# A change to a kernel

A Trainium2 kernel in Tile. Each change is traced through the code before it is run; then its result is given, and at the end why.

## The inputs

From the reference program:

~~~python
D_MODEL = 1024
BATCH = 1
SEQ = 512
DEPTH = 1
CTX_LEN = 256
GRID_W = 64
D_MIX = D_MODEL
D_CONV = D_MIX // 2
D_RWKV = D_MIX - D_CONV
RWKV_HEAD = 64
RWKV_HEADS = D_RWKV // RWKV_HEAD
W_LORA = 64
A_LORA = 64
G_LORA = 128
N_DIR = 2
D_FF = ((8 * D_MODEL // 3 + 127) // 128) * 128
PROJ = 3 * D_CONV + 3 * D_RWKV + W_LORA + A_LORA + G_LORA
RMS_EPS = 1e-6
GN_EPS = 64e-5
DECAY_SCALE = math.exp(-0.5)
MIX_WIDTH = D_MODEL
HG_HEADS = 4
HG_DK = 128
HG_DV = 128
HG_KEY_WIDTH = HG_HEADS * HG_DK
HG_VAL_WIDTH = HG_HEADS * HG_DV
HG_CHUNK = 64
ATT_HEADS = 8
ATT_KV_HEADS = 2
ATT_GROUP = ATT_HEADS // ATT_KV_HEADS
ATT_HD = 64
ATT_Q_WIDTH = ATT_HEADS * ATT_HD
ATT_KV_WIDTH = ATT_KV_HEADS * ATT_HD
WINDOW = 128
ATT_BLOCK = 128
HG_COLS = 2 * HG_KEY_WIDTH + 2 * HG_VAL_WIDTH
ATT_COLS = ATT_Q_WIDTH + 2 * ATT_KV_WIDTH
IN_COLS = HG_COLS + ATT_COLS
D_FF_2 = 2816
CONV_W = 3
EPS = 1e-6
_drawn_inputs = setup_inputs
def setup_inputs(seed=0):
    out = dict(first_inputs(seed))
    for name, value in second_inputs(seed + 1).items():
        if name != "x":
            out[name + "_2"] = value
    return out
def setup_inputs(seed=0):
    import zlib
    import numpy as np
    out = dict(_drawn_inputs(seed))
    spreads = {}
    factors = {'ctx': 3.706,
     'c_ctx': 8.0,
     'rw_w_up': 3.573,
     'rw_k_k': 8.0,
     'rw_k_a': 5.677,
     'rw_ln_g': 3.886,
     'rw_ln_b': 8.0,
     'ffn_conv_b': 8.0,
     'b_attn_2': 3.978,
     'hg_norm_w_2': 5.973,
     'sinks_2': 8.0,
     'norm_ffn_w_2': 3.902,
     'conv_b_2': 5.795,
     'final_norm_w_2': 2.865}
    for name, (base, spread) in spreads.items():
        noise = np.random.default_rng([zlib.crc32(name.encode()), seed]).standard_normal(out[name].shape)
        drawn = base * np.exp(spread * noise) if base else spread * noise
        out[name] = __import__('jax').numpy.asarray(drawn.astype(out[name].dtype))
    for name, factor in factors.items():
        out[name] = (out[name] * factor).astype(out[name].dtype)
    return out
~~~

## The kernel

This version passes the check below. Parts that the changes do not touch are left out, as marked.

~~~python
# ... lines 1 to 5 stand in the diff
from concourse import mybir
F32 = mybir.dt.float32
F32R = mybir.dt.float32r
I32 = mybir.dt.int32
AF = mybir.ActivationFunctionType
ALU = mybir.AluOpType
AX = mybir.AxisListType
PSUM = bass.MemoryType.PSUM
P = 128
NX = 512
NC_ = 256
NT = NX + NC_
KD = 8
FF = 22
CDEC = math.exp(-0.5)
VEC = {}
# ... lines 22 to 36 left out
def lay(I):
# ... lines 38 to 76 left out
    o["whi"] = np.ascontiguousarray(g["w_in_2"][0][:, 1024:1536].reshape(4, 2, P, 512).transpose(0, 2, 1, 3))
# ... lines 78 to 97 left out
    tri = np.zeros((P, 8, P), f)
    ss, tt = np.arange(P)[:, None], np.arange(P)[None, :]
    for l in range(7):
        m = 64 >> l
        tri[:, l] = (ss // (2 * m) == tt // (2 * m)) & (ss % (2 * m) < m) & (tt % (2 * m) >= m)
    tri[:, 7] = ss == tt
# ... lines 104 to 110 stand in the diff
        if self.dbg_ is not None:
            self.dbg_(name, ap)
    def v(self, name, i=0, n=1):
        o, _ = VEC[name]
        return self.vec[:, o + i:o + i + n]
# ... lines 116 to 118 left out
    def wsplit(self, ap, kc, n, sub=None):
        nc = self.nc
        sub = sub or kc
        his, los = [], []
        for i in range(0, kc, sub):
            m = min(sub, kc - i)
            w = self.wp.tile([P, m, n], F32, tag="w", name="w", bufs=self.wbufs)
            nc.sync.dma_start(out=w, in_=ap[:, i:i + m, :])
            hi = self.wp.tile([P, m, n], F32R, tag="whi", name="whi", bufs=self.wsbufs)
            lo = self.wp.tile([P, m, n], F32R, tag="wlo", name="wlo", bufs=self.wsbufs)
            self.split(hi, lo, w)
            his.append(hi)
            los.append(lo)
        return lambda k: (his[k // sub][:, k % sub, :], los[k // sub][:, k % sub, :])
    def mm3(self, out, terms, first=True, last=True):
        nc = self.nc
        n = len(terms)
        for i, (lh, ll, rh, rl) in enumerate(terms):
            nc.tensor.matmul(out, lh, rh, start=(first and i == 0), stop=False)
            nc.tensor.matmul(out, lh, rl, start=False, stop=False)
            nc.tensor.matmul(out, ll, rh, start=False, stop=(last and i == n - 1))
    def psax(self, n=512, name="px"):
        return self.ps.tile([P, n], F32, tag="ax", name=name, bufs=self.axbufs)
    def psmm(self, n=512, name="pm"):
        return self.ps.tile([P, n], F32, tag="mm", name=name, bufs=self.mmbufs)
    def split(self, hi, lo, src):
        self.nc.scalar.activation(out=hi, in_=src, func=AF.Copy)
        self.nc.vector.tensor_tensor(out=lo, in0=src, in1=hi.bitcast(F32), op=ALU.subtract)
    def rsqrt_bc(self, acc, T, inv_n, eps, pool, tag="rs"):
        nc = self.nc
        nj = T // P
# ... lines 150 to 153 left out
        nc.vector.tensor_scalar(out=m, in0=s, scalar1=inv_n, scalar2=eps, op0=ALU.mult, op1=ALU.add)
        r = pool.tile([P, nj], F32, tag=tag + "r", name="nr", bufs=2)
        nc.gpsimd.tensor_tensor(out=r, in0=m, in1=self.mhalf[:, 0:nj], op=ALU.pow)
        d = pool.tile([P, nj, P], F32, tag=tag + "d", name="nd", bufs=1)
        nc.vector.tensor_tensor(out=d, in0=self.c("ident").unsqueeze(1).to_broadcast([P, nj, P]), in1=r.unsqueeze(2).to_broadcast([P, nj, P]), op=ALU.mult)
# ... lines 159 to 172 stand in the diff
            yield
        nc.scalar.activation(out=row, in_=pm, func=AF.Copy)
        pt = ps.tile([P, P], F32, tag=pstag, name="adat", bufs=psbufs)
        nc.tensor.transpose(pt, row, self.c("ident"))
        ab = self.v("ada_b", 4 * q, 4)
        nc.vector.tensor_tensor(out=self.mod[:, 4 * q:4 * q + 4, :], in0=pt.rearrange("p (j i) -> p j i", i=32)[:, :, 0:2], in1=ab.unsqueeze(2).to_broadcast([P, 4, 2]), op=ALU.add)
    def pool(self, es, name, **k):
        return es.enter_context(self.tc.tile_pool(name=name, bufs=1, reuse_waits="tile", **k))
    def psum(self, es, name, side="left"):
        return self.pool(es, name, space=PSUM, side=side)
    def build(self):
        tc = self.tc
        with ExitStack() as es:
            self.dr = es.enter_context(tc.tile_pool(name="dr", bufs=1, space=bass.MemoryType.DRAM))
            p0 = self.p0 = self.pool(es, "p0", side="left")
# ... lines 188 to 194 left out
            with ExitStack() as er:
                r0 = self.r0 = self.pool(er, "r0", side="left")
                self.vt = r0.tile([P, 6, 512], F32, name="vt")
                self.lin = [r0.tile([P, NT], F32R, name=f"lin{i}") for i in range(2)]
                self.sg = r0.tile([P, NX], F32, name="sg")
                self.rD, self.kD, self.kkD = [[self.dr.tile([P, n], F32, name=f"{t}D{j}") for j in range(4)] for t, n in (("r", NX), ("k", NT), ("kk", NT))]
                st = lambda p, name, shape: p.tile([P] + shape, F32, name=name)
                KB = [st(r0, f"KB0{d}", [12, 2, 64]) for d in range(2)]
                KR = [st(r0, f"KR0{d}", [1280]) for d in range(2)]
                XT0, XT1 = self.XT0, _ = st(r0, "XT0", [24, 64]), zxb[:, 5:8, :].rearrange("p a (b c) -> p (a b) c", c=64)
                self.sets = [{"KB": KB, "KR": KR, "XT": (XT0, XT1, XT0, None)[j]} for j in range(4)]
                hc = [r0.tile([P, 6, NC_], F32R, tag=f"KB1{d}", name="hc", bufs=1) for d in range(2)]
                hc.append(r0.tile([P, 5, NC_], F32R, tag="KR10", name="hc", bufs=1))
# ... lines 208 to 226 left out
    def sets1(self):
        r0 = self.r0
        KB = [r0.tile([P, 12, 2, 64], F32, tag=f"KB1{d}", name=f"KB1{d}", bufs=1) for d in range(2)]
        KR = [r0.tile([P, 1280], F32, tag=f"KR1{d}", name=f"KR1{d}", bufs=1) for d in range(2)]
        for j in (1, 3):
            self.sets[j].update(KB=KB, KR=KR)
    def t3(self, name, tag):
        return self.pp.tile([P, 780], F32, tag=tag, name=name, bufs=1)[:, 0:NT]
    def proj(self):
        nc, A, r1, p0 = self.nc, self.A, self.r1, self.p0
# ... lines 237 to 239 left out
        cc = self.pp.tile([P, KD, 2], F32, tag="bo", name="cc", bufs=2)
        nc.sync.dma_start(out=cc, in_=A["cc"])
        for k in range(KD):
            e = nc.scalar if k % 2 else nc.sync
            e.dma_start(out=xT[1][k], in_=A["cT"][:, k, :])
            e.dma_start(out=xT[0][k], in_=A["xT"][:, k, :])
        nc.scalar.dma_start(out=self.cst[:, 0:na], in_=A["cst"][:, 0:na])
        nc.scalar.dma_start(out=self.vec, in_=A["vec"])
        nc.scalar.dma_start(out=self.cst[:, na:], in_=A["cst"][:, na:])
        nc.gpsimd.memset(self.mhalf, -0.5)
        nc.gpsimd.memset(self.scz, 0.0)
        th = self.pp.tile([P, KD, 2], F32, tag="bo", name="th", bufs=2)
        nc.scalar.activation(out=th, in_=cc, func=AF.Tanh, scale=0.5)
        nc.vector.tensor_scalar(out=th, in0=th, scalar1=0.5, scalar2=0.5, op0=ALU.mult, op1=ALU.add)
        nc.vector.tensor_tensor(out=self.scz[:, :, 0:2], in0=th, in1=cc, op=ALU.mult)
        ht = [f"h{t}{k}" for k in range(KD) for t in ("hi", "lo")]
        slots = [r1.tile([P, 1, 512], F32, tag=t, name="adaw", bufs=1) for t in ht]
        k4 = lambda t: [t[:, i * 512:(i + 1) * 512].unsqueeze(1) for i in range(t.shape[1] // 512)]
        slots += [self.vt[:, i:i + 1, :] for i in range(6)]
        slots += k4(self.XT0.rearrange("p a b -> p (a b)")) + k4(self.sets[0]["KR"][0]) + k4(self.sets[0]["KR"][1])
# ... lines 260 to 266 stand in the diff
        for kc in range(KD):
            sq = self.t3("sq", "cs" if kc % 2 else "ta") if kc else acc
            for i in range(2):
                nc.scalar.activation(out=sq[:, C[i]], in_=xT[i][kc], func=AF.Square)
            if kc:
                nc.vector.tensor_tensor(out=acc, in0=acc, in1=sq, op=ALU.add)
        bcc, _ = self.rsqrt_bc(acc[:, 0:NC_], NC_, 1.0 / 1024, 1e-6, self.pp)
        bcx, _ = self.rsqrt_bc(acc[:, NC_:NT], NX, 1.0 / 1024, 1e-6, self.pp)
        for kc in range(KD):
            for i, bc in enumerate((bcx, bcc)):
                nc.vector.tensor_tensor(out=xT[i][kc], in0=xT[i][kc], in1=bc, op=ALU.mult)
        hhi = [[None] * KD, self.hc[0]]
        hlo = [[None] * KD, self.hc[1]]
        G = self.pp.tile([P, KD, 2], F32, tag="bo", name="G", bufs=2)
        for kc in range(KD):
            if kc % 4 == 0:
                ks = slice(kc, kc + 4)
                nc.vector.scalar_tensor_tensor(out=G[:, ks], in0=self.mod[:, 8 + kc:12 + kc], scalar=1.0, in1=self.v("norm1", kc, 4).unsqueeze(2).to_broadcast([P, 4, 2]), op0=ALU.add, op1=ALU.mult)
            hhi[0][kc], hlo[0][kc] = (r1.tile([P, NX], F32R, tag=f"h{t}{kc}", name="h" + t, bufs=1) for t in ("hi", "lo"))
            for i in range(2):
                g, sh = G[:, kc, i:i + 1], self.mod[:, kc, i:i + 1]
                nc.scalar.activation(out=hhi[i][kc], in_=xT[i][kc], func=AF.Identity, scale=g, bias=sh)
                nc.vector.tensor_scalar(out=xT[i][kc], in0=xT[i][kc], scalar1=g, scalar2=sh, op0=ALU.mult, op1=ALU.add)
                nc.vector.tensor_tensor(out=hlo[i][kc], in0=xT[i][kc], in1=hhi[i][kc].bitcast(F32), op=ALU.subtract)
        for t in (self.BK, self.AKD, *(t["XT"] for t in self.sets[:2])):
            nc.gpsimd.memset(t, 0.0)
        def tile_of(u, x=True, c=True):
            w = self.wsplit(A["win"][u], KD, P, 4)
            out = []
            for on, i, n in ((x, 0, NX), (c, 1, NC_)):
                if on:
                    pm = self.psmm(n)
                    self.mm3(pm, [(*w(k), hhi[i][k], hlo[i][k]) for k in range(KD)])
                    out.append(pm)
            return out
        px, pc = tile_of(24)
# ... lines 303 to 348 left out
        for j in range(4):
            px, = tile_of(12 + j, c=False)
            step()
            rt = self.zx[j]
# ... lines 353 to 356 left out
        for _ in self.prep(0):
            pass
        pv = [self.psmm() for _ in range(4)] + [self.psax() for _ in range(2)]
        for i in range(4):
            w = self.wsplit(A["wv"][i], 2, 512, 1)
            for tb in range(6):
                g, t0 = (1, tb * P) if tb < 2 else (0, tb * P - NC_)
                self.mm3(pv[tb], [(hhi[g][2 * i + a][:, t0:t0 + P], hlo[g][2 * i + a][:, t0:t0 + P], *w(a)) for a in range(2)], i == 0, i == 3)
        for tb in range(6):
            nc.scalar.activation(out=self.vt[:, tb, :], in_=pv[tb], func=AF.Copy)
        self.sets1()
        self.todo = self.prep(1)
# ... lines 369 to 372 left out
        for j in range(4):
# ... lines 374 to 381 left out
            nc.scalar.activation(out=t, in_=u[:, 0:NX], func=AF.Copy, scale=self.v("conva", j))
            for i in (1, 2):
                nc.vector.scalar_tensor_tensor(out=t, in0=u[:, i:i + NX], scalar=self.v("conva", 4 * i + j), in1=t, op0=ALU.mult, op1=ALU.add)
# ... lines 385 to 388 left out
            for _ in range(self.RC):
                next(self.todo, None)
    def consts(self):
# ... lines 392 to 394 left out
        nc.vector.tensor_scalar(out=self.kah[:, 1, :], in0=self.v("ka", 0, 4), scalar1=-0.5, scalar2=1.0, op0=ALU.mult, op1=ALU.add)
        nc.vector.tensor_tensor(out=self.rkh, in0=self.v("rk", 0, 4).unsqueeze(2).to_broadcast([P, 4, 2]), in1=self.c("hind").unsqueeze(1).to_broadcast([P, 4, 2]), op=ALU.mult)
    def rwkv(self, es, ep):
        nc, r2 = self.nc, self.r2
        st = lambda name, shape: r2.tile([P] + shape, F32, name=name)
# ... lines 400 to 406 left out
        todo = self.todo
        for j in range(4):
            if j == 3:
                ep.close()
# ... lines 411 to 417 stand in the diff
                break
            self.chain(j, self.S[j], todo)
            nxt = self.prep(j + 2) if j < 2 else iter(())
            for _ in todo:
                pass
# ... lines 423 to 432 stand in the diff
        S = self.S[j] = dict(ST, PC=[])
        psm = lambda n, name: self.psp.tile([P, n], F32, tag="mm", name=name, bufs=1)
        t3r = lambda name, n=780: pp.tile([P, 780], F32, tag=name, name=name, bufs=1)[:, 0:n]
        kt = pp.tile([P, NT], F32, tag="kt", name="kt", bufs=1)
        kk = pp.tile([P, NT], F32, tag="kk", name="kk", bufs=1)
        rt = pp.tile([P, NX], F32, tag="rt", name="rt", bufs=1)
        nc.sync.dma_start(out=kt, in_=self.kD[j])
        nc.sync.dma_start(out=kk, in_=self.kkD[j])
        nc.sync.dma_start(out=rt, in_=self.rD[j])
        lw = pp.tile([P, 4, P], F32, tag="lw", name="lw", bufs=1)
        nc.sync.dma_start(out=lw, in_=self.A["lora"][:, j])
        lh = pp.tile([P, 4, P], F32R, tag="lh", name="lh", bufs=1)
        nc.scalar.activation(out=lh, in_=lw, func=AF.Copy)
        ll = pp.tile([P, 4, P], F32R, tag="ll", name="ll", bufs=1)
        nc.vector.tensor_tensor(out=ll, in0=lw, in1=lh.bitcast(F32), op=ALU.subtract)
        rk = pp.tile([P, 780], F32, tag="b1", name="rk", bufs=1)[:, 0:NX]
        nc.gpsimd.tensor_tensor(out=rk, in0=rt, in1=kt[:, NC_:NT], op=ALU.mult)
# ... lines 450 to 456 stand in the diff
        AKO = S["AKO"] = pp.tile([P, 24, 32], F32, tag="AKO", name="AKO", bufs=2)
        for d in range(2):
            def lora(i, out, bias):
                for a, b in ((0, NC_), (NC_, NT)):
# ... lines 461 to 463 left out
                    nc.scalar.activation(out=out[:, a // 64:b // 64, :], in_=ch(pm), func=AF.Tanh, scale=0.5, bias=bias)
            yield
# ... lines 466 to 472 left out
            yield
            cs = t3r("cs")
            if d == 0:
                nc.vector.tensor_tensor_scan(cs, self.c("scan"), sg, 0.0, ALU.mult, ALU.add)
            else:
                nc.vector.tensor_tensor_scan(cs[:, ::-1], self.c("scan"), sg[:, ::-1], 0.0, ALU.mult, ALU.add)
            c65 = cs.rearrange("p (c t) -> p c t", t=65)
            pi = sg[:, 0:NT]
# ... lines 481 to 487 stand in the diff
            yield
            ta = t3r("ta", NT)
            lora(1, ch(ta), self.hb[:, 8 + 4 * d + j:8 + 4 * d + j + 1])
            kb, kr = ST["KB"][d], ST["KR"][d]
            ks, bs = d, 1 - d
            yield
            b1 = t3r("b1", NT)
            nc.vector.scalar_tensor_tensor(out=b1, in0=ta, scalar=1.0, in1=kk, op0=ALU.add, op1=ALU.mult)
            nc.vector.scalar_tensor_tensor(out=kb[:, :, bs, :], in0=ch(b1), scalar=0.5, in1=ch(pi), op0=ALU.mult, op1=ALU.mult)
            nc.scalar.activation(out=ta, in_=ta, func=AF.Identity, scale=self.kah[:, 0, j:j + 1], bias=self.kah[:, 1, j:j + 1])
            nc.vector.tensor_tensor(out=b1, in0=ta, in1=kt, op=ALU.mult)
            nc.vector.tensor_tensor(out=kb[:, :, ks, :], in0=ch(b1), in1=ch(pi), op=ALU.mult)
            yield
# ... lines 501 to 504 left out
            nc.vector.tensor_tensor(out=krx[:, :, 1, :], in0=ch(rt), in1=inc[:, 4:12, :], op=ALU.mult)
            yield
# ... lines 507 to 514 left out
            for q in range(3):
                yield
# ... lines 517 to 520 left out
                pv = pa.rearrange("p (a t) -> p a t", t=64)
# ... lines 522 to 529 left out
    def inverse(self, j):
        nc, pp = self.nc, self.pp
# ... lines 532 to 537 left out
        for k in range(31):
            if k % 4 == 0:
                yield
# ... lines 541 to 547 left out
        yield
        N = 24
        for o, F in ((64, F1), (0, F2)):
            for q in range(2):
                r = slice(o + 32 * q, o + 32 * q + 32)
                nc.scalar.activation(out=XT[r, 0:N, 32 * q:32 * q + 32], in_=F[r, 0:N, :], func=AF.Copy)
        T = big("T")
        b0, b1 = [slice(o, o + 32) for o in (0, 64)], [slice(o + 32, o + 64) for o in (0, 64)]
        yield
        ps = lambda name: self.psp.tile([P, 16, 32], F32, tag="inv", name=name, bufs=1)
        for p0, p1 in ((0, 16), (16, N)):
            pt = ps("pt")
# ... lines 560 to 562 left out
            for i in range(2):
                nc.scalar.activation(out=T[b1[i], p0:p1, :], in_=pt[b1[i], 0:p1 - p0, :], func=AF.Copy)
        yield
        for p0, p1 in ((0, 16), (16, N)):
            pt = ps("po")
            for p in range(p0, p1):
                nc.tensor.matmul(pt[b1[0], p - p0, :], F1[b1[0], p, :], T[b1[0], p, :], start=True, stop=True)
                nc.tensor.matmul(pt[b0[1], p - p0, :], T[b1[1], p, :], F1[b1[1], p, :], start=True, stop=True)
            nc.scalar.activation(out=XT[b1[0], p0:p1, 0:32], in_=pt[b1[0], 0:p1 - p0, :], func=AF.Copy, scale=-1.0)
# ... lines 572 to 579 stand in the diff
        Y = [r2.tile([P, 4, P], F32, tag=f"Y{d}", name="Y", bufs=2) for d in range(2)]
        chunk = lambda d, g: g if d == 0 else (3 - g if g < 4 else 15 - g)
        cells = {}
        def pair(i, d):
            c0 = min(chunk(d, 2 * i), chunk(d, 2 * i + 1))
            x = c0 >= 4
            W = P if x else 64
            kr, kb = S["KR"][d], S["KB"][d]
            bk, A = self.BKR[d][i % 2], self.AS[d][i % 2]
            o = 256 + (c0 - 4) * P if x else c0 * 64
            src = kr[:, o:o + 2 * W].rearrange("p (c t) -> p c t", c=2)
            ps = self.ps2.tile([P, 2, 2, W], F32, tag="sc", name="psc", bufs=2)
            for h in range(2):
                r = slice(64 * h, 64 * h + 64)
                nc.sync.dma_start(out=bk[r, :, h, 0:W], in_=src[r])
            for c in range(2):
                rhs = bk[:, c, :, 0:W]
                nc.tensor.matmul(ps[:, c], kb[:, c0 + c].rearrange("p a t -> p (a t)"), rhs, start=True, stop=True)
            m = self.c(f"m{d}").bitcast(I32)[:, 0:W]
            nc.vector.copy_predicated(A[:, :, :, 0:W].rearrange("p c h t -> p (c h) t"), m.unsqueeze(1).to_broadcast([P, 4, W]), ps.rearrange("p c h t -> p (c h) t"))
# ... lines 600 to 603 left out
            nc.scalar.activation(out=kt, in_=pt, func=AF.Copy)
            for c in range(2):
                cells[d, c0 + c] = (A[:, c], kt[:, c, :], kr[:, o + c * W:o + c * W + W], W)
        for g in range(12):
# ... lines 608 to 610 left out
            for d in range(2):
                c = chunk(d, g)
                A, KBt, KR, W = cells.pop((d, c))
                x = W == P
                vr, ur = slice(64 * d, 64 * d + 64), slice(64 - 64 * d, 128 - 64 * d)
                VU = self.VU[d][g % 3]
                nc.gpsimd.tensor_copy(out=VU[vr], in_=self.vt[64 * (c % 2):64 * (c % 2) + 64, c // 2, j * P:(j + 1) * P])
                p1 = self.ps2.tile([P, P], F32, tag=f"c1{d}", name="p1", bufs=1)
                S0 = self.S0[d]
                if g:
                    nc.tensor.matmul(p1[0:W], KR, S0, start=True, stop=False)
                for h in range(2):
                    hs = slice(64 * h, 64 * h + 64)
                    nc.tensor.matmul(p1[0:64, hs], A[:, h, 0:64], VU[:, hs], start=(g == 0), stop=(g == 0 or h == 1))
                R = self.R[d][g % 2]
                nc.scalar.activation(out=R[64 - 64 * d:128 - 64 * d], in_=p1[0:64], func=AF.Copy)
                p2 = self.ps2.tile([P, P], F32, tag=f"c2{d}", name="p2", bufs=1)
                for h in range(2):
                    hs = slice(64 * h, 64 * h + 64)
                    nc.tensor.matmul(p2[ur, hs], XT[:, 2 * c + h, :], R[:, hs], start=True, stop=True)
                nc.scalar.activation(out=VU[ur], in_=p2[ur], func=AF.Copy, scale=-1.0)
                if g < 11:
# ... lines 633 to 636 left out
                    for h in range(2):
                        hs = slice(64 * h, 64 * h + 64)
                        nc.scalar.activation(out=S0[hs, hs], in_=p3[hs, hs], func=AF.Copy, scale=S["PC"][d][hs, c:c + 1])
                if x:
                    for h in range(2):
                        hs = slice(64 * h, 64 * h + 64)
# ... lines 643 to 649 stand in the diff
        nc, r2 = self.nc, self.r2
        t2 = lambda name: r2.tile([P, 4, 2, 64], F32, tag="g2", name=name, bufs=3)
        sm = lambda name: r2.tile([P, 4, 2], F32, tag="gs", name=name, bufs=4)
        ys = t2("ys")
        nc.gpsimd.tensor_tensor(out=ys.rearrange("p n h v -> p n (h v)"), in0=Y[0], in1=Y[1], op=ALU.add)
# ... lines 655 to 657 left out
        nc.vector.tensor_reduce(out=m, in_=ys, axis=AX.X, op=ALU.add)
# ... lines 659 to 664 left out
        nc.vector.tensor_reduce(out=v, in_=sq, axis=AX.X, op=ALU.add)
        nc.vector.tensor_scalar(out=v, in0=v, scalar1=1.0 / 64, scalar2=64e-5, op0=ALU.mult, op1=ALU.add)
# ... lines 667 to 670 left out
        nc.gpsimd.tensor_tensor(out=bv, in0=self.vt[:, 2:6, j * P:(j + 1) * P].rearrange("p n (h v) -> p n h v", h=2), in1=bo.unsqueeze(3).to_broadcast([P, 4, 2, 64]), op=ALU.mult)
        z = self.zx[4 + j]
        py = self.ps2.tile([P, 4, P], F32, tag="sc", name="py", bufs=2)
        for i in range(4):
            nc.tensor.transpose(py[:, i, :], yc[:, i].rearrange("p h v -> p (h v)"), self.c("ident"))
        nc.scalar.activation(out=z, in_=py.rearrange("p a b -> p (a b)"), func=AF.Identity, scale=self.v("lng", j), bias=self.v("lnb", j))
        pv = self.ps2.tile([P, 4, P], F32, tag="sc", name="pv", bufs=2)
        for i in range(4):
            nc.tensor.transpose(pv[:, i, :], bv[:, i].rearrange("p h v -> p (h v)"), self.c("ident"))
        nc.vector.tensor_tensor(out=z, in0=pv.rearrange("p a b -> p (a b)"), in1=z, op=ALU.add)
# ... lines 681 to 687 left out
    def tail(self):
        nc, A = self.nc, self.A
        with ExitStack() as es:
            ea = es.enter_context(ExitStack())
            pa = self.pool(ea, "pmix", side="right")
            self.ahi = [pa.tile([P, NX], F32R, name=f"ahi{i}") for i in range(8)]
            self.alo = [pa.tile([P, NX], F32R, name=f"alo{i}") for i in range(8)]
            self.bc = self.wp.tile([P, NX], F32, name="bc")
            self.rt = self.wp.tile([P, 4], F32, name="rt")
# ... lines 697 to 735 left out
    def sumsq(self, acc, x, scale=1.0):
# ... lines 737 to 746 left out
    def out_proj1(self):
        nc = self.nc
        g1, sh = self.mod[:, 16:24, 0], self.mod[:, 24:32, 0]
        G = self.q.tile([P, KD], F32, name="G2")
# ... lines 751 to 762 left out
        H = NX // 2
        for hf in range(2):
# ... lines 765 to 772 left out
            bc, _ = self.rsqrt_bc(acc, H, 1.0 / 1024, 1e-6, self.q)
# ... lines 774 to 808 left out
    def ffn_up1(self):
        nc, u = self.nc, self.A["fup"]
        pms = self.linear_halves([u[0], u[FF], u[1], u[FF + 1]])
        for j in range(FF):
# ... lines 813 to 816 left out
            pv = pms.pop(0) if pms else self.linear(u[FF + j])
            nc.vector.tensor_tensor(out=acc, in0=pv, in1=acc, op=ALU.mult)
            self.split(self.hid[j][0], self.hid[j][1], acc)
    def ffn_up2(self):
        nc = self.nc
        for j in range(FF):
# ... lines 823 to 828 left out
            pv = self.linear(self.A["wu2"][j])
# ... lines 830 to 833 left out
    def out_proj2(self, act):
# ... lines 835 to 843 left out
        bc, _ = self.rsqrt_bc(acc, NX, 1.0 / 1024, 1e-6, self.q)
        nc.scalar.activation(out=self.bc, in_=bc, func=AF.Copy)
    def ffn_down1(self):
# ... lines 847 to 872 left out
        nc.vector.tensor_scalar(out=m2, in0=m2, scalar1=1.0 / 1024, scalar2=1e-6, op0=ALU.mult, op1=ALU.add)
# ... lines 874 to 876 left out
        for r in (r2, r1):
# ... lines 878 to 881 left out
            bcs.append(bc)
        nc.scalar.activation(out=self.bc, in_=bcs[0], func=AF.Copy)
# ... lines 884 to 886 left out
    def mixer2(self):
        nc, q, A = self.nc, self.q, self.A
        t512 = lambda name: q.tile([P, NX], F32, name=name)
        tri = q.tile([P, 8, P], F32, name="tri")
        nc.scalar.dma_start(out=tri, in_=A["tri"])
        sinks = q.tile([P, 8], F32, name="sinks")
        nc.scalar.dma_start(out=sinks, in_=A["sinks"])
# ... lines 894 to 896 left out
        e0, e1 = q.tile([P, 4], F32, name="e0"), q.tile([P, 4], F32, name="e1")
        for e, l in ((e0, l0), (e1, l1)):
            nc.vector.tensor_tensor(out=e, in0=l, in1=lm, op=ALU.subtract)
            nc.scalar.activation(out=e, in_=e, func=AF.Exp)
        nc.vector.tensor_tensor(out=e1, in0=e0, in1=e1, op=ALU.add)
# ... lines 902 to 910 stand in the diff
        scaled = lambda u, t: nc.vector.tensor_tensor(out=t, in0=self.linear(win[u]), in1=self.bc, op=ALU.mult)
# ... lines 912 to 921 stand in the diff
            nc.scalar.activation(out=sh[h], in_=sh[h], func=AF.Ln)
            bb = t512(f"b{h}")
# ... lines 924 to 939 stand in the diff
        avt = q.tile([P, 4, P], F32, name="avt")
        def unit_q(h):
            pm = self.linear(win[h])
            nc.vector.scalar_tensor_tensor(out=qg[h], in0=pm, scalar=128.0 ** -0.5, in1=self.bc, op0=ALU.mult, op1=ALU.mult)
        def unit_s(h):
            scaled(12 + h, sh[h])
            t = q.tile([P, NX], F32, tag="th", name="th", bufs=1)
            nc.scalar.activation(out=t, in_=sh[h], func=AF.Tanh, scale=0.5)
            nc.vector.scalar_tensor_tensor(out=sh[h], in0=t, scalar=1.0, in1=sh[h], op0=ALU.add, op1=ALU.mult)
        def unit_a(u, t, i):
            scaled(u, t)
            nc.scalar.activation(out=t, in_=t, func=AF.Identity, bias=self.v("battn", i))
        def unit_k():
            ak = q.tile([P, NX], F32, tag="th", name="ak", bufs=1)
            unit_a(20, ak, 4)
            for g in range(2):
                nc.gpsimd.memset(kz[g], 0.0)
                for e in range(2):
                    nc.gpsimd.tensor_copy(out=kz[g][64 * e:64 * e + 64, e, P:], in_=ak[64 * g:64 * g + 64, :])
        def unit_v():
            av = q.tile([P, NX], F32, tag="th", name="av", bufs=1)
            unit_a(21, av, 5)
            pt = self.ps.tile([P, NX], F32, tag="at", name="avt", bufs=2)
# ... lines 963 to 979 stand in the diff
            self.split(self.ahi[4 + k], self.alo[4 + k], aq[k])
    def hgrn(self, h, qg, kg, b, vt, sh, tri, hgh):
        nc, q = self.nc, self.q
        st = q.tile([P, 4, P], F32, tag="st", name="st", bufs=2)
        nc.gpsimd.memset(st, 0.0)
        tmp = lambda name, tag, n=2: q.tile([P, NX], F32, tag=tag, name=name, bufs=n)
        for l in range(8):
            yield
            if l < 7:
# ... lines 989 to 1000 left out
                nc.vector.tensor_tensor(out=kv[:, :, 0, :], in0=dv[:, :, 0, :], in1=v4(kg)[:, :, 0, :], op=ALU.mult)
                nc.vector.tensor_tensor(out=kv[:, :, 1, :], in0=dv[:, :, 1, :], in1=v4(qg)[:, :, 1, :], op=ALU.mult)
                l_, r_ = qk, qk
            else:
                l_, r_ = kg, qg
            pm = self.ps.tile([P, 4, P], F32, tag="hs", name="hs", bufs=2)
            for c in range(4):
                nc.tensor.matmul(pm[:, c, :], l_[:, c * P:(c + 1) * P], r_[:, c * P:(c + 1) * P], start=True, stop=True)
            nc.vector.copy_predicated(st, tri.bitcast(I32)[:, l:l + 1, :].to_broadcast([P, 4, P]), pm)
        yield
# ... lines 1011 to 1025 left out
        nc.scalar.activation(out=kt, in_=pk, func=AF.Copy)
        yield
        po = self.ps.tile([P, 4, P], F32, tag="po", name="po", bufs=1)
        S = None
        for c in range(4):
            vv = vt[:, c, h * P:(h + 1) * P]
            nc.tensor.matmul(po[:, c, :], st[:, c, :], vv, start=True, stop=(c == 0))
            if c:
                nc.tensor.matmul(po[:, c, :], qe[:, c * P:(c + 1) * P], S, start=False, stop=True)
            if c < 3:
                ps = self.ps.tile([P, P], F32, tag="ho", name="sn", bufs=1)
                nc.tensor.matmul(ps, kt[:, c * P:(c + 1) * P], vv, start=True, stop=True)
                Sn = q.tile([P, P], F32, tag="S", name="S", bufs=3)
                if c:
                    nc.vector.scalar_tensor_tensor(out=Sn, in0=S, scalar=bl[:, c:c + 1], in1=ps, op0=ALU.mult, op1=ALU.add)
                else:
                    nc.scalar.activation(out=Sn, in_=ps, func=AF.Copy)
                S = Sn
        sq = tmp("hsq", "df")
        nc.scalar.activation(out=sq, in_=po.rearrange("p c v -> p (c v)"), func=AF.Square)
        ss = q.tile([P, 4], F32, tag="hss", name="hss", bufs=2)
        nc.vector.tensor_reduce(out=ss, in_=sq.rearrange("p (c v) -> p c v", v=P), axis=AX.X, op=ALU.add)
        nc.vector.tensor_scalar(out=ss, in0=ss, scalar1=1.0 / P, scalar2=1e-6, op0=ALU.mult, op1=ALU.add)
        r = q.tile([P, 4], F32, tag="hr", name="hr", bufs=2)
        nc.gpsimd.tensor_tensor(out=r, in0=ss, in1=self.mhalf[:, 0:4], op=ALU.pow)
        o = q.tile([P, 4, P], F32, tag="ho", name="ho", bufs=2)
        nc.vector.tensor_tensor(out=o, in0=po, in1=r.unsqueeze(2).to_broadcast([P, 4, P]), op=ALU.mult)
        yield
        pt = self.ps.tile([P, NX], F32, tag="ho", name="hot", bufs=1)
        for c in range(4):
            nc.tensor.transpose(pt[:, c * P:(c + 1) * P], o[:, c, :], self.c("ident"))
        nc.vector.scalar_tensor_tensor(out=sh, in0=pt, scalar=hgh, in1=sh, op0=ALU.mult, op1=ALU.mult)
    def attn(self, j, aq, kz, avt, sinks):
        nc, q = self.nc, self.q
        g = j // 2
        for n in range(4):
            yield
            K0 = P if n == 0 else 0
            W = 256 - K0
            ps = self.ps.tile([P, 2, W], F32, tag="at", name="as", bufs=2)
            nc.tensor.matmul(ps, aq[:, n * P:(n + 1) * P], kz[:, :, n * P + K0:n * P + 256], start=True, stop=True)
            s = q.tile([P, 2, W], F32, tag="as", name="as", bufs=2)
            mask = self.c("att")[:, K0:256].unsqueeze(1).to_broadcast([P, 2, W])
            nc.vector.scalar_tensor_tensor(out=s, in0=ps, scalar=0.125, in1=mask, op0=ALU.mult, op1=ALU.add)
            sm = lambda name: q.tile([P, 2], F32, tag=name, name=name, bufs=3)
            m, nm, den, es = sm("am"), sm("anm"), sm("aden"), sm("aes")
            nc.vector.tensor_reduce(out=m, in_=s, axis=AX.X, op=ALU.max)
            sk = sinks[:, 2 * j:2 * j + 2]
            nc.vector.tensor_tensor(out=m, in0=m, in1=sk, op=ALU.max)
            nc.vector.tensor_scalar(out=nm, in0=m, scalar1=-1.0, scalar2=None, op0=ALU.mult)
            nc.vector.tensor_tensor(out=es, in0=sk, in1=m, op=ALU.subtract)
            nc.scalar.activation(out=es, in_=es, func=AF.Exp)
            for e in range(2):
                nc.scalar.activation(out=s[:, e, :], in_=s[:, e, :], func=AF.Exp, bias=nm[:, e:e + 1], accum_out=den[:, e:e + 1])
            nc.vector.tensor_tensor(out=den, in0=den, in1=es, op=ALU.add)
            nc.vector.reciprocal(out=den, in_=den)
            for e in range(2):
                nc.vector.tensor_scalar(out=s[:, e, :], in0=s[:, e, :], scalar1=den[:, e:e + 1], scalar2=None, op0=ALU.mult)
            nb = W // P
            pt = self.ps.tile([P, 2 * nb, P], F32, tag="at", name="apt", bufs=2)
            for e in range(2):
                for i in range(nb):
                    nc.tensor.transpose(pt[:, e * nb + i, :], s[:, e, i * P:(i + 1) * P], self.c("ident"))
            pT = q.tile([P, 2 * nb, P], F32, tag="apT", name="apT", bufs=3)
            nc.scalar.activation(out=pT, in_=pt, func=AF.Copy)
            po = self.ps.tile([P, P], F32, tag="at", name="ao", bufs=2)
            for e in range(2):
                for i in range(nb):
                    kb = n - nb + 1 + i
                    nc.tensor.matmul(po[64 * e:64 * e + 64, :], avt[:, kb, 64 * g:64 * g + 64], pT[:, e * nb + i, :], start=(i == 0), stop=(i == nb - 1))
            nc.scalar.activation(out=aq[:, n * P:(n + 1) * P], in_=po, func=AF.Copy)
    def ffn_down2(self):
        nc, q, A, hid = self.nc, self.q, self.A, self.hid
        free = [self.p2.tile([P, NX], F32, tag=f"a{t}{i}", name="free", bufs=1) for t in "hl" for i in range(8)]
        y0, fnw, out = free[0:4], free[4:6], free[8:16]
        for i in range(2):
            nc.scalar.dma_start(out=fnw[i], in_=A["fnw"][:, i * NX:i * NX + NX])
        ss = q.tile([P, 2, 4], F32, name="ss")
        for c in range(2):
# ... lines 1105 to 1108 left out
            for k0 in range(0, FF, 2):
                w = self.wsplit(A["wd2"][c, k0:k0 + 2].rearrange("k p n -> p k n"), 2, NX)
                for t in range(4):
                    ts = slice(t * P, (t + 1) * P)
                    self.mm3(pms[t], [(hid[k0 + a][0][:, ts], hid[k0 + a][1][:, ts], *w(a)) for a in range(2)], False, k0 == FF - 2)
            for t in range(4):
# ... lines 1115 to 1120 left out
                nc.vector.tensor_tensor(out=m, in0=ss[:, 0, t:t + 1], in1=ss[:, 1, t:t + 1], op=ALU.add)
                nc.vector.tensor_scalar(out=m, in0=m, scalar1=1.0 / 1024, scalar2=1e-6, op0=ALU.mult, op1=ALU.add)
                r = q.tile([P, 1], F32, tag="fr", name="fr", bufs=4)
                nc.gpsimd.tensor_tensor(out=r, in0=m, in1=self.mhalf[:, 0:1], op=ALU.pow)
                for i, y in enumerate((y0[t], pms[t])):
                    o = out[2 * t + i]
                    nc.vector.scalar_tensor_tensor(out=o, in0=y, scalar=r, in1=fnw[i], op0=ALU.mult, op1=ALU.mult)
                    nc.sync.dma_start(out=A["out"][t * P:(t + 1) * P, i * NX:i * NX + NX], in_=o)
def kernel(**inputs):
    import concourse.bacc as bacc
    from concourse.bass_utils import run_bass_kernel_spmd
    arrays = lay(inputs)
    nc = bacc.Bacc("TRN2", target_bir_lowering=False, num_devices=1)
    A = {n: nc.dram_tensor("in_" + n, a.shape, F32, kind="ExternalInput").ap() for n, a in arrays.items()}
    A["out"] = nc.dram_tensor("out", (NX, 1024), F32, kind="ExternalOutput").ap()
# ... lines 1136 to 1139 left out
~~~

## The check

Each version is built for the chip and then run in the instruction-level simulator with its race detector on. The run must end, and the outputs must be finite and agree with the reference within bounds. A version can fail by a data race, a semaphore race, a deadlock, NaN or inf, wrong values, a read of memory that it has not written, or a refusal by the build. The simulator fills memory that was never written with NaN and refuses most reads of bytes that still belong to an earlier tile. Tile gives a tile its slot at its first write; tiles of one tag take their slots in the order in which the code first writes them, while other ready work may be reordered; a deadlock over slots is found when the kernel is built. The race detector takes semaphore waits and drains, with what follows from them, as order. Queue order serves between TensorE's matmuls and transposes, except in the row-tile case below; on another engine it does not order a compute instruction's write after an earlier compute instruction's read, whatever the distance. It also counts as data races, when nothing orders them, two engines on one PSUM bank and 32-partition quadrant, reads included; two matmuls from different row tiles of one tiling mode into one bank and quadrant; and two Pool instructions in which different Q7 cores both read or both write the same 16 partitions, the cores being counted from each operand's start partition. A wait on an engine's compute instruction covers its earlier compute instructions. Most reads of SBUF or PSUM bytes last written under another tensor's name are refused, padding included.

## Change 1, to the kernel above

~~~diff
--- before.py
+++ after.py
@@ -1,5 +1,6 @@
 import math
 from contextlib import ExitStack
+from itertools import chain
 import numpy as np
 import concourse.bass as bass
 import concourse.tile as tile
@@ -104,7 +105,10 @@
     o["tri"] = tri
     return o
 class K:
-    RA, RB, RC = 6, 4, 5
+    MU = [i / 18 for i in range(18)]
+    MH = [(1.5 + i * 17 / 46) / 18 for i in range(46)]
+    MT = [(8.5 + i * 10 / 17) / 18 for i in range(17)]
+    RA, RB, RC, RD = 6, 4, 5, 2
     def __init__(self, tc, A, dbg=None, stop=99):
         self.tc, self.nc, self.A, self.dbg_, self.stop = tc, tc.nc, A, dbg, stop
     def dbg(self, name, ap):
@@ -159,14 +163,19 @@
         bc = self.psax(T, "nbc")
         nc.tensor.matmul(bc, self.c("ones"), d.rearrange("p a b -> p (a b)"), start=True, stop=True)
         return bc, r
+    def ada_load(self, q, tiles):
+        kc = 0
+        for w in tiles:
+            n = w.shape[1]
+            self.nc.sync.dma_start(out=w, in_=self.A["adaw"][q, :, kc:kc + n, :])
+            kc += n
+        return tiles
     def ada(self, q, tiles, row, ps, pstag, psbufs):
         nc = self.nc
         pm = ps.tile([P, P], F32, tag=pstag, name="adap", bufs=psbufs)
         kc = 0
         for w in tiles:
-            n = w.shape[1]
-            nc.sync.dma_start(out=w, in_=self.A["adaw"][q, :, kc:kc + n, :])
-            for i in range(n):
+            for i in range(w.shape[1]):
                 for j in range(4):
                     nc.tensor.matmul(pm[32 * j:32 * j + 32, :], self.scz[:, kc, :], w[:, i, j * P:(j + 1) * P], start=(kc == 0), stop=(kc == KD - 1))
                 kc += 1
@@ -260,7 +269,7 @@
         slots += [self.wp.tile([P, 1, 512], F32, tag="w", name="adaw", bufs=self.wbufs) for _ in range(32 - len(slots))]
         for i, q in enumerate((2, 0, 3, 1)):
             row = self.t3("adar", "b1")[:, 0:P]
-            for _ in self.ada(q, slots[8 * i:8 * i + 8], row, self.ps, "mm", self.mmbufs):
+            for _ in self.ada(q, self.ada_load(q, slots[8 * i:8 * i + 8]), row, self.ps, "mm", self.mmbufs):
                 pass
         C = (slice(NC_, NT), slice(0, NC_))
         acc = self.t3("acc", "sg")
@@ -411,7 +420,7 @@
                 self.wp = self.pool(es, "wp", side="right")
                 self.mmbufs, self.axbufs, self.wbufs, self.wsbufs = 6, 2, 3, 4
                 with ExitStack() as ea:
-                    todo = self.ada12(self.psum(ea, "psa", side="right"))
+                    todo = self.ada12(4, 12, self.psum(ea, "psa", side="right"), "ad", 2)
                     self.chain(j, self.S[j], todo)
                     for _ in todo:
                         pass
@@ -423,10 +432,20 @@
             for _ in range(self.RA):
                 next(nxt, None)
             todo = nxt
-    def ada12(self, ps):
-        for q in range(4, 12):
-            row = self.wp.tile([P, P], F32, tag="ar", name="adar", bufs=1)
-            yield from self.ada(q, [self.wp.tile([P, 2, 512], F32, tag="w", name="adaw", bufs=self.wbufs) for _ in range(4)], row, ps, "ad", 2)
+    def ada12(self, q0, q1, ps, tag, bufs):
+        tags, n = [("w", self.wbufs), ("whi", self.wsbufs), ("wlo", self.wsbufs)], 0
+        nxt = []
+        for q in range(q0, q1 + 1):
+            now, nxt = nxt, []
+            if q < q1:
+                for _ in range(4):
+                    t, b = tags[n % 3]
+                    n += 1
+                    nxt.append(self.wp.tile([P, 2, 512], F32, tag=t, name="adaw", bufs=b))
+                self.ada_load(q, nxt)
+            if now:
+                row = self.wp.tile([P, P], F32, tag="ar", name="adar", bufs=1)
+                yield from self.ada(q - 1, now, row, ps, tag, bufs)
     def prep(self, j):
         nc, pp = self.nc, self.pp
         ST = self.sets[j]
@@ -450,7 +469,7 @@
         pb = psm(8, "pb")
         for i in range(4):
             nc.tensor.matmul(pb[:, 2 * i:2 * i + 2], rk[:, i * P:(i + 1) * P], self.rkh[:, j, :], start=True, stop=True)
-        bo = pp.tile([P, 4, 2], F32, tag="bo4", name="bo", bufs=4)
+        bo = self.r0.tile([P, 4, 2], F32, tag="bo4", name="bo", bufs=4)
         nc.scalar.activation(out=bo.rearrange("p a b -> p (a b)"), in_=pb, func=AF.Copy)
         S["bo"] = bo
         ch = lambda t: t.rearrange("p (c t) -> p c t", t=64)
@@ -481,7 +500,7 @@
             nc.scalar.activation(out=ch(pi), in_=c65[:, :, lo:lo + 64], func=AF.Exp, scale=0.5 * CDEC)
             nc.scalar.activation(out=cs, in_=cs, func=AF.Exp, scale=-0.5 * CDEC)
             inc, exc = c65[:, :, lo:lo + 64], c65[:, :, d:d + 64]
-            pc = pp.tile([P, 12], F32, tag="pc", name="pc", bufs=8)
+            pc = self.r0.tile([P, 12], F32, tag="pc", name="pc", bufs=8)
             e = 64 * lo
             nc.gpsimd.tensor_copy(out=pc.unsqueeze(2), in_=c65[:, :, e:e + 1])
             S["PC"].append(pc)
@@ -572,8 +591,6 @@
             nc.scalar.activation(out=XT[b0[1], p0:p1, 32:64], in_=pt[b0[1], 0:p1 - p0, :], func=AF.Copy, scale=-1.0)
         if j == 1:
             self.dbg("XT", XT)
-    def rate(self, g):
-        return self.RB
     def chain(self, j, S, todo):
         nc, r2 = self.nc, self.r2
         XT = S["XT"]
@@ -643,7 +660,7 @@
                         nc.tensor.matmul(p1[64:128, hs], A[:, h, 64:128], VU[:, hs], start=False, stop=(h == 1))
                     cx = c - 4
                     nc.scalar.activation(out=Y[d][64 * (cx % 2):64 * (cx % 2) + 64, cx // 2, :], in_=p1[64:128], func=AF.Copy)
-            for _ in range(self.rate(g)):
+            for _ in range(self.RB if j < 3 else self.RD):
                 next(todo, None)
         self.gn(j, Y, S["bo"])
     def gn(self, j, Y, bo):
@@ -902,9 +919,11 @@
         nc.vector.reciprocal(out=e1, in_=e1)
         hgh = q.tile([P, 1], F32, name="hgh")
         nc.vector.tensor_scalar(out=hgh, in0=self.v("hgn"), scalar1=0.5, scalar2=None, op0=ALU.mult)
-        lb, oml = q.tile([P, 4], F32, name="lb"), q.tile([P, 4], F32, name="oml")
-        nc.vector.tensor_tensor(out=lb, in0=e0, in1=e1, op=ALU.mult)
-        nc.vector.tensor_scalar(out=oml, in0=lb, scalar1=-1.0, scalar2=1.0, op0=ALU.mult, op1=ALU.add)
+        hlb, hom, nom = (q.tile([P, 4], F32, name=n) for n in ("hlb", "hom", "nom"))
+        nc.vector.tensor_tensor(out=hlb, in0=e0, in1=e1, op=ALU.mult)
+        nc.vector.tensor_scalar(out=hom, in0=hlb, scalar1=-0.5, scalar2=0.5, op0=ALU.mult, op1=ALU.add)
+        nc.vector.tensor_scalar(out=nom, in0=hom, scalar1=-1.0, scalar2=None, op0=ALU.mult)
+        nc.vector.tensor_scalar(out=hlb, in0=hlb, scalar1=0.5, scalar2=0.5, op0=ALU.mult, op1=ALU.add)
         win = A["win2"]
         kg, b = [], []
         sh = [t512(f"sh{h}") for h in range(4)]
@@ -912,10 +931,10 @@
         for h in range(4):
             f = sh[h]
             scaled(4 + h, f)
-            nc.scalar.activation(out=f, in_=f, func=AF.Sigmoid)
-            nc.vector.tensor_scalar(out=f, in0=f, scalar1=oml[:, h:h + 1], scalar2=lb[:, h:h + 1], op0=ALU.mult, op1=ALU.add)
+            nc.scalar.activation(out=f, in_=f, func=AF.Tanh, scale=0.5)
             k = t512(f"kg{h}")
-            nc.vector.tensor_scalar(out=k, in0=f, scalar1=-1.0, scalar2=1.0, op0=ALU.mult, op1=ALU.add)
+            nc.vector.tensor_scalar(out=k, in0=f, scalar1=nom[:, h:h + 1], scalar2=hom[:, h:h + 1], op0=ALU.mult, op1=ALU.add)
+            nc.vector.tensor_scalar(out=f, in0=f, scalar1=hom[:, h:h + 1], scalar2=hlb[:, h:h + 1], op0=ALU.mult, op1=ALU.add)
             nc.vector.tensor_scalar(out=f, in0=f, scalar1=2.0 ** -64, scalar2=None, op0=ALU.max)
             kg.append(k)
         for h in range(4):
@@ -924,16 +943,7 @@
             for c in range(4):
                 nc.vector.tensor_tensor_scan(bb[:, c * P:(c + 1) * P], self.c("ones"), sh[h][:, c * P:(c + 1) * P], 0.0, ALU.mult, ALU.add)
             b.append(bb)
-        tags = [("mm", 2), ("mm", 2), ("hs", 2), ("hs", 2)]
-        pv = [self.ps.tile([P, NX], F32, tag=t, name="pv", bufs=n) for t, n in tags]
-        for i in range(4):
-            w = self.wsplit(A["whi"][i], 2, NX)
-            for tb in range(4):
-                t0 = tb * P
-                self.mm3(pv[tb], [(self.ahi[2 * i + a][:, t0:t0 + P], self.alo[2 * i + a][:, t0:t0 + P], *w(a)) for a in range(2)], i == 0, i == 3)
         vt = q.tile([P, 4, NX], F32, name="vt2")
-        for tb in range(4):
-            nc.scalar.activation(out=vt[:, tb, :], in_=pv[tb], func=AF.Copy, scale=self.rt[:, tb:tb + 1])
         qg = [t512(f"qg{h}") for h in range(4)]
         aq = [t512(f"aq{j}") for j in range(4)]
         kz = [q.tile([P, 2, P + NX], F32, name=f"kz{g}") for g in range(2)]
@@ -963,17 +973,33 @@
             for i in range(4):
                 nc.tensor.transpose(pt[:, i * P:(i + 1) * P], av[:, i * P:(i + 1) * P], self.c("ident"))
             nc.scalar.activation(out=avt.rearrange("p a b -> p (a b)"), in_=pt, func=AF.Copy)
-        hg = lambda h: self.hgrn(h, qg[h], kg[h], b[h], vt, sh[h], tri, hgh)
-        at = lambda j: self.attn(j, aq[j], kz[j // 2], avt, sinks)
-        unit_q(0)
-        units = [lambda: unit_q(1), lambda: unit_s(0), lambda: unit_q(2), lambda: unit_s(1), lambda: unit_k(), lambda: unit_v(),
-                 lambda: unit_a(16, aq[0], 0), lambda: unit_q(3), lambda: unit_a(17, aq[1], 1), lambda: unit_s(2), lambda: unit_s(3),
-                 lambda: unit_a(18, aq[2], 2), lambda: unit_a(19, aq[3], 3)]
-        for i, g in enumerate((hg(0), hg(1), at(0), hg(2), at(1), hg(3), at(2), at(3))):
-            for s, _ in enumerate(g):
-                if s % 2 == 0 and units:
-                    units.pop(0)()
-        assert not units
+        def units_v2():
+            pv = [self.ps.tile([P, NX], F32, tag=t, name="pv", bufs=2) for t in ("mm", "mm", "at", "at")]
+            for i in range(4):
+                w = self.wsplit(A["whi"][i], 2, NX)
+                for tb in range(4):
+                    t0 = tb * P
+                    self.mm3(pv[tb], [(self.ahi[2 * i + a][:, t0:t0 + P], self.alo[2 * i + a][:, t0:t0 + P], *w(a)) for a in range(2)], i == 0, i == 3)
+                yield
+            for tb in range(4):
+                nc.scalar.activation(out=vt[:, tb, :], in_=pv[tb], func=AF.Copy, scale=self.rt[:, tb:tb + 1])
+        def units():
+            unit_q(0)
+            yield
+            yield from units_v2()
+            for f, *a in ((unit_k,), (unit_v,), (unit_a, 16, aq[0], 0), (unit_q, 1), (unit_s, 0), (unit_a, 17, aq[1], 1), (unit_q, 2), (unit_s, 1),
+                          (unit_a, 18, aq[2], 2), (unit_q, 3), (unit_s, 2), (unit_a, 19, aq[3], 3), (unit_s, 3)):
+                f(*a)
+                yield
+        H = chain(*(self.hgrn(h, qg[h], kg[h], b[h], vt, sh[h], tri, hgh) for h in range(4)))
+        T = chain(*(self.attn(j, aq[j], kz[j // 2], avt, sinks) for j in range(4)))
+        todo = sorted([(x, 0) for x in self.MU] + [(x, 1) for x in self.MH] + [(x, 2) for x in self.MT])
+        G = (units(), H, T)
+        for _, i in todo:
+            next(G[i], None)
+        for g in G:
+            for _ in g:
+                pass
         self.dbg("z1", sh[1])
         for k in range(4):
             self.split(self.ahi[k], self.alo[k], sh[k])
~~~

### Trace

1. The diff, in order.
- `chain` is imported. Class lists `MU`, `MH`, `MT` and `RD = 2` are added.
- `ada_load` takes the `adaw` DMAs out of `ada`. `proj` calls it on `slots[8*i:8*i+8]`.
- `ada12` takes a range, a PSUM tag and bufs. It rotates weight tiles over tags `w`, `whi`, `wlo` and loads one q ahead.
- `bo` (tag `bo4`) and `pc` move from `pp` to `r0`.
- `rate` goes; the chain steps `RB` or `RD` times.
- In `mixer2`, `lb`/`oml` become `hlb`/`hom`/`nom`, and Sigmoid becomes Tanh.
- The `pv` block moves into `units_v2` with tags mm, mm, at, at.
- The interleave becomes three generators, merged by sorted times.

2. `ada_load` in `proj`: each slice of 8 tiles has `n = w.shape[1]` = 1, so kc runs 0..7 and each DMA fills the tile that `ada` reads. `ada` still counts kc from 0 to 7 with `start=(kc == 0)` and `stop=(kc == KD - 1)`. The bytes are the same and Tile tracks the DMA-to-matmul dependency. Closed.

3. `ada12(4, 12, ...)`: at q=4, `nxt` gets tags w, whi, wlo, w and `now` is empty. At q=5 the new tiles are whi, wlo, w, whi, and `ada(4, now)` runs. Does prefetch exceed the slots? The eight live tiles use w 3 of 3, whi 3 of 4 and wlo 2 of 4. At q=6 the tiles are wlo, w, whi, wlo. The w tile waits for q=4's first w tile, whose readers are already emitted by the `yield from` at q=5. At q=12 no load happens and `ada(11)` runs, so q=4..11 are all covered. Each tile is 2*512*4 = 4 KiB, the same as a `wsplit` tile with kc 2. No cycle appears.

4. `bo`/`pc` in `r0`: per partition these take 4 slots of 32 bytes and 8 of 64 bytes, which is small. Readers are `gn` and the `scale=S["PC"]` activation, both inside the life of `r0`. At j == 3 `ep.close()` ends the preparation pool, and with the move to `r0` these tiles no longer lie in it. Closed.

5. Gate algebra: `hlb` = lb, `hom` = 0.5 - 0.5 lb, `nom` = -`hom`, then `hlb` becomes 0.5 + 0.5 lb. With t = tanh(x/2), f = hom*t + hlb = lb + (1-lb)*sigmoid(x), and k = hom - hom*t = 1 - f. The k line reads `f` before the in-place rewrite. The values are right.

6. PSUM: `pv` takes both slots of `mm` and both of `at`. Could another user ask for either in the meantime? `linear` is next called by `unit_k`, after the four `vt` copies, and attention starts later. The hgrn body uses `hs`, `po` and `ho`. The tags listed come to 2+2+2+1+1 = 8 banks. No clash.

7. Unit calls, by `next` number at time i (in eighteenths):
- time 0: `unit_q(0)`
- times 1 to 4: `units_v2` i=0..3
- time 5: the four `vt` copies, then `unit_k`
- time 6: `unit_v`
- time 7: `unit_a(16)`
- time 8: `unit_q(1)`
- time 9: `unit_s(0)`
- time 10: `unit_a(17)`
- time 11: `unit_q(2)`
- time 12: `unit_s(1)`
- time 13: `unit_a(18)`
- time 14: `unit_q(3)`
- time 15: `unit_s(2)`
- time 16: `unit_a(19)`
- time 17: `unit_s(3)`

8. Attention: call n is at 8.5 + (n-1)*10/17, with four yields per j. The n=0 body of j=0 runs at call 2, time 9.09, after `aq[0]` (7), `kz` (5) and `avt` (6). For j=1 it is call 6, time 11.44, after 10. For j=2 it is call 10, time 13.79, after 13. For j=3 it is call 14, time 16.15, after 16. All reads follow their writes, the last narrowly.

9. hgrn: call n is at 1.5 + (n-1)*17/46. Printed yields per head: 8 in the `l` loop, one after it, one after the `kt` copy, one after `o`, so 11. Lines 989 to 1000 and 1011 to 1025 are left out, and a yield there would shift the count. 46 calls lie close to 4*11+1 = 45, which fits 11; `MT`'s 17 is 4*4+1 in the same manner.

10. Head 0: call 2 at 1.87 runs l=0 and reads `kg[0]` and `qg[0]` (time 0), so it is good. The section with `vv = vt[:, c, ...]` is call 11 at 5.20, after the `vt` copies at 5. That holds.

11. Head 0's end: call 12 at 5.57 emits `nc.vector.scalar_tensor_tensor(out=sh, in0=pt, scalar=hgh, in1=sh, ...)`. Who wrote `sh[0]`? Only the gate path, which ended with `AF.Ln`. `unit_s(0)` comes at 9 and then overwrites `sh[0]` through `scaled(12 + h, sh[h])`. Head 0's result is lost, so the values would be wrong.

12. Head 1: the same call 12 enters hgrn(1) up to its first yield. Call 13, at 1.5 + 12*0.3696 = 5.93, runs l=0: `kv[:, :, 1, :]` is made from `dv` and `v4(qg)[:, :, 1, :]` with `qg[1]`. Its only writer is `unit_q(1)` at time 8, emitted later. Does an earlier write exist? `qg = [t512(f"qg{h}") ...]` only declares the tile, and the list is filled nowhere else. Tile derives dependencies from traced order, so the read has no producer. With 11 yields, the l=0..5 reads at calls 13 to 18 (5.93 to 7.78) all precede time 8.

13. Later heads: head 2 first reads `qg[2]` at call 24, time 10.0, before 11. Head 3 reads `qg[3]` at call 35, time 14.07, after 14. To put `qg[1]` in time, at least 17 yields per head would be needed, and 21 for `sh[0]`. The printed lines give 11.

14. Ranking: the read of `qg[1]` before any write is fixed by Python's trace order, whatever the schedule. It is met before any output comparison could show step 11's wrong values. The forecast is a read of memory never written, with the unseen yields as the remaining doubt.

Verdict before the run: it reads memory that it has not written, or goes out of bounds (chance of passing: 13 in 100).

### Result

The version read memory that it had not written, or went out of bounds.

~~~text
RuntimeError: Attempt to read data for sbuf tensor qg1_9277 (id: 935) accessed memory that's potentially conflicting with
  - hl9_6487 (line 725, 
~~~

## Trying a fix

Step 12 found this: `qg1_9277` is `qg[1]`, read by head 1 at call 13 before `unit_q(1)`; line 725 belongs to the conflicting `hl9_6487`. Steps 11 and 13 show the same slip. All come from `MH` starting at 1.5, so its start is moved.

~~~diff
--- before.py
+++ after.py
@@ -107,5 +107,5 @@
 class K:
     MU = [i / 18 for i in range(18)]
-    MH = [(1.5 + i * 17 / 46) / 18 for i in range(46)]
+    MH = [(5.5 + i * 17 / 46) / 18 for i in range(46)]
     MT = [(8.5 + i * 10 / 17) / 18 for i in range(17)]
     RA, RB, RC, RD = 6, 4, 5, 2
~~~

With 11 yields per head, calls 12, 23, 34 and 45 fall at 9.57, 13.63, 17.70 and 21.76, after `unit_s` at 9, 12, 15 and 17. Calls 13, 24 and 35 follow `unit_q` at 8, 11 and 14. Extra unseen yields only delay them. Attention keeps its times and no tile is added. The changed interleaving could still expose a slot or race fault in left-out lines, but a pass is likely. Chance of passing: 86 in 100.

The patched version passed the check.

The run confirms that starting `MH` at 5.5 removes the unwritten read, and the outputs agree, so steps 11 and 13 are closed too; the patched version was not run on a chip. The patch cures the fault. It gives up overlap in traced order: no head's work lies beside `units_v2`, and head 3's calls 35 to 45 start at 18.07, after the last unit (17) and attention call (17.91). Moving `unit_q` and `unit_s` up the list in `units` would not be enough by itself with `MH` at 1.5. Only the entry at time 5 comes before call 12 (5.57) and call 13 (5.93), and both `unit_s(0)` and `unit_q(1)` are due by then. The 11 yields are those printed; left-out lines could hold more.

## Why change 1 failed

The units, `hgrn` and `attn` generators are merged by the times in `MU`, `MH` and `MT`. Python's call order is the traced order, and Tile can tie a read only to a write traced before it. A tile that is rewritten in place needs the same care: `unit_s(h)` has to be traced before head h's last section multiplies into `sh[h]`.

In the parent kernel, units were popped at every second yield of `hg(0)`, so `unit_q(1)` and `unit_s(0)` ran during head 0, ahead of both uses.

By the code a chip would be harmed too: head 1 would compute on another tile's stale bytes.

The trace in hindsight. Step 12 decided it, resting on the timetable of step 7 and the 11 yields of step 9. Step 9 left the yield count open because of left-out lines; the message and the pass both fit 11. Step 11's second fault is real by the code, though no run showed it alone. Heads 1 and 2 share it, with ends at 9.63 against 12 and 13.70 against 15. The patched version does not have it.

To carry over. When interleaved generators are rescheduled by a list of times, tabulate for each head the call that first reads or rewrites each shared tile against the call that writes it, counting the yields per head.
